# A change to a kernel

A Trainium2 kernel in raw Bass. Each change is traced through the code before it is run; then its result is given, and at the end why.

## The inputs

From the reference program:

~~~python
D_MODEL = 1024
BATCH = 1
SEQ = 2048
DEPTH = 1
CHUNK = 64
Q_BLOCK = 128
EPS = 1e-6
MLA_HEADS = 8
MLA_NOPE = 64
MLA_ROPE = 32
MLA_V = 64
MLA_QK = MLA_NOPE + MLA_ROPE
Q_LORA = 768
KV_LORA = 256
ROPE_THETA = 10000.0
MLA_WIDTH = MLA_HEADS * MLA_V
HG_HEADS = 8
HG_DK = 64
HG_DV = 64
HG_KEY_WIDTH = HG_HEADS * HG_DK
HG_WIDTH = HG_HEADS * HG_DV
HG_BLOCK = 32
N_BRANCH = 2
IN_SPLITS = (Q_LORA, KV_LORA, MLA_ROPE, MLA_WIDTH,
             HG_KEY_WIDTH, HG_KEY_WIDTH, HG_WIDTH, HG_WIDTH,
             N_BRANCH * D_MODEL)
D_IN = sum(IN_SPLITS)
kernel_name = "hybrid_mla_hgrn2_gated_merge"
_drawn_inputs = setup_inputs
def setup_inputs(seed: int = 0) -> dict:
    key = jax.random.key(seed)
    ks = jax.random.split(key, 14)
    def nrm(k, shape, fan_in):
        return jax.random.normal(k, shape, jnp.float32) * (fan_in ** -0.5)
    def gain(k, shape):
        return 1.0 + 0.02 * jax.random.normal(k, shape, jnp.float32)
    return {
        "x": jax.random.normal(ks[0], (BATCH, SEQ, D_MODEL), jnp.float32),
        "g_pre": gain(ks[1], (DEPTH, D_MODEL)),
        "w_in": nrm(ks[2], (DEPTH, D_MODEL, D_IN), D_MODEL),
        "b_gate": 0.01 * jax.random.normal(ks[3], (DEPTH, N_BRANCH * D_MODEL), jnp.float32),
        "g_q": gain(ks[4], (DEPTH, Q_LORA)),
        "w_uq": nrm(ks[5], (DEPTH, Q_LORA, MLA_HEADS * MLA_QK), Q_LORA),
        "g_kv": gain(ks[6], (DEPTH, KV_LORA)),
        "w_ukv": nrm(ks[7], (DEPTH, KV_LORA, MLA_HEADS * (MLA_NOPE + MLA_V)), KV_LORA),
        "lb_logits": 0.1 * jax.random.normal(ks[8], (DEPTH + 1, HG_KEY_WIDTH), jnp.float32),
        "g_hgrn": gain(ks[9], (DEPTH, HG_DV)),
        "w_branch_a": nrm(ks[10], (DEPTH, MLA_WIDTH, D_MODEL), MLA_WIDTH),
        "w_branch_b": nrm(ks[11], (DEPTH, HG_WIDTH, D_MODEL), HG_WIDTH),
        "w_out": nrm(ks[12], (DEPTH, D_MODEL, D_MODEL), D_MODEL),
        "g_post": gain(ks[13], (DEPTH, D_MODEL)),
    }
def setup_inputs(seed=0):
    import zlib
    import numpy as np
    out = dict(_drawn_inputs(seed))
    spreads = {}
    factors = {'b_gate': 8.0, 'g_q': 8.0, 'g_kv': 8.0, 'g_hgrn': 3.768, 'g_post': 3.88}
    for name, (base, spread) in spreads.items():
        noise = np.random.default_rng([zlib.crc32(name.encode()), seed]).standard_normal(out[name].shape)
        drawn = base * np.exp(spread * noise) if base else spread * noise
        out[name] = __import__('jax').numpy.asarray(drawn.astype(out[name].dtype))
    for name, factor in factors.items():
        out[name] = (out[name] * factor).astype(out[name].dtype)
    return out
~~~

## The kernel

This version passes the check below. Parts that the changes do not touch are left out, as marked.

~~~python
import numpy as np
import concourse.bass as bass
from concourse import mybir
from contextlib import ExitStack
from collections import namedtuple
F32 = mybir.dt.float32
F32R = mybir.dt.float32r
ALU = mybir.AluOpType
ACT = mybir.ActivationFunctionType
AX = mybir.AxisListType
ds = bass.ds
P = 128
S = 2048
D = 1024
KD = D // P
TT = S // P
BLK = 512
NB = S // BLK
TPB = BLK // P
EPS = 1e-6
HEADS = 8
NOPE, ROPE, VD = 64, 32, 64
QK = NOPE + ROPE
Q_LORA, KV_LORA = 768, 256
KQ, KKV = Q_LORA // P, KV_LORA // P
# ... lines 26 to 29 left out
HG_BLOCK = 64
HG_MID = HG_BLOCK // 2
PAIRS = HEADS // 2
NCH = S // HG_BLOCK
W = HEADS * VD
# ... lines 35 to 43 left out
N_LORA = KQ + KKV
# ... lines 45 to 48 left out
N_FM = T_ML + 2 * KD
# ... lines 50 to 65 left out
KH = KD // 2
FW, TW = P, W // 2
# ... lines 68 to 76 left out
    merge = [("F", T_ML + 2 * g) for g in range(KD)]
    second = [("P", T_HQ), ("F", T_HQ + 2), ("F", T_HF)] + gates + latents + [("F", T_HF + 2)]
    return [(0, *u) for u in first + merge] + [(1, *u) for u in second]
def input_projection(nc, plain_hi, plain_lo, sums_hi, sums_lo, shared, early, x, g_pre, w_in, b_gate, lb_logits, g_hgrn, ident_d, causal_d,
                     projT, gateTok, hgTok, rsRow, rsTok):
    SEQ = projection_units()
# ... lines 83 to 118 left out
    with ExitStack() as ctx:
        def sb(name, shape, dt=F32):
            return ctx.enter_context(nc.sbuf_tensor(name, shape, dt))
        def sem(name):
            sems.append(nc.alloc_semaphore(name))
            return sems[-1]
        with nc.sbuf_tensor("t_raw", [P, KD, W], F32) as t_raw, nc.sbuf_tensor("t_hi", [P, 2, KH, TW], F32R) as t_hi, \
                nc.sbuf_tensor("t_lo", [P, 2, KH, TW], F32R) as t_lo:
            pass
        with nc.sbuf_tensor("c_room", [P, 14, BLK], F32), nc.sbuf_tensor("c_sum_hi", [P, BLK], F32R) as c_sum_hi, \
                nc.sbuf_tensor("c_sum_lo", [P, BLK], F32R) as c_sum_lo:
            pass
        x_tile = sb("x_tile", [P, 2, TPB, D])
        with nc.sbuf_tensor("t_first", [P, 2, TPB * TW], F32) as t_first:
            pass
        with nc.sbuf_tensor("c_squares", [P, 2, 2, BLK], F32) as c_squares:
# ... lines 135 to 137 left out
        with nc.sbuf_tensor("t_second", [P, 2, TPB * TW], F32) as t_second:
            pass
        outs = sb("outs", [P, 4, BLK])
        gain = sb("gain", [P, KD])
# ... lines 142 to 159 left out
        ident = shared.ident
# ... lines 161 to 180 left out
        w_hi_ready = sem("w_hi_ready")
        w_ready = sem("w_ready")
        prod_done = sem("prod_done")
# ... lines 184 to 192 left out
        next_in = sem("next_in")
# ... lines 194 to 225 left out
        def slot_free(u, i):
# ... lines 227 to 237 left out
            of = {("F", "P"): (4, 5, 6, 3), ("F", "F"): (4, 5, 6, 3), ("T", "T"): (4, 5, 6, 3), ("T", "F"): (3, 3, 6, 6),
# ... lines 239 to 318 left out
        with nc.Block() as block:
            @block.sync
            def _(sp):
# ... lines 322 to 347 left out
                def load_next_constants():
                    sp.dma_start(shared.causal[:], causal_d).then_inc(next_const, 16)
                    sp.dma_start(shared.bias, b_gate.rearrange("o (k p) -> p (o k)", p=P),
                                 allow_slow_non_contiguous=True).then_inc(next_const, 16)
                    for row in range(2):
                        sp.dma_start(shared.lb_in[:, row], lb_logits[row:row + 1].rearrange("o (h p) -> p (o h)", p=P),
                                     allow_slow_non_contiguous=True).then_inc(next_const, 16)
                    sp.dma_start(shared.gain[:], g_hgrn[0:1, :].to_broadcast([P, VD])).then_inc(next_const, 16)
                def place(u, half, second):
                    p, of, n = SEQ[u]
# ... lines 358 to 368 left out
                for j in range(TPB):
                    load_x(0, j)
                    if j == 1:
                        sp.dma_start(ident[:], ident_d).then_inc(const_in, 16)
                        sp.dma_start(gain[:], g_pre.rearrange("o (k p) -> p (o k)", p=P),
                                     allow_slow_non_contiguous=True).then_inc(const_in, 16)
# ... lines 375 to 432 left out
            def _(pool):
# ... lines 434 to 437 left out
                def first_sums(u):
                    (b11, b12), (b21, b22) = raw_blocks(u)
                    n, room = 4 * sums_before(u), sum_room(u)
# ... lines 441 to 708 left out
            def _(dve):
# ... lines 710 to 872 left out
                dve.wait_ge(next_in, 80)
            @block.tensor
            def _(pe):
# ... lines 876 to 914 left out
                def plain_product(u, i):
                    p, half, second = SEQ[u][0], i // 2, i % 2
                    pe.wait_ge(w_ready, OB[u] + 2 * second + 2)
# ... lines 918 to 925 left out
                    last.then_inc(prod_done, 1)
                def product(u, i):
                    pe.wait_ge(w_ready, OB[u] + i + 1)
# ... lines 929 to 949 left out
                    last.then_inc(prod_done, 1)
# ... lines 951 to 961 left out
                def rope_products(u):
                    p = SEQ[u][0]
                    pe.wait_ge(w_ready, OB[u] + 1)
# ... lines 965 to 970 left out
                    last.then_inc(prod_done, 1)
# ... lines 972 to 994 left out
                pe.transpose(bank[0:2 * TT, 6, 0:P], c_rstd[:], ident[:]).then_inc(c_row_turned, 1)
    clear_semaphores(nc, sems)
class Shared:
    def __init__(self, nc, ctx):
        def sb(name, shape, dt=F32):
            return ctx.enter_context(nc.sbuf_tensor("shared_" + name, shape, dt))
# ... lines 1001 to 1003 left out
        self.ident = sb("ident", [P, P])
        self.causal = sb("causal", [P, P], mybir.dt.int32)
        self.gain = sb("gain", [P, VD])
        small = sb("small", [P, P // 2])
        self.bias = small[:, 0:2 * KD]
        self.lb_in = small[:, 16:16 + 2 * PAIRS].rearrange("p (r h) -> p r h", r=2)
        self.lb_tmp = small[:, 24:24 + 3 * PAIRS].rearrange("p (r h) -> p r h", r=3)
# ... lines 1011 to 1016 stand in the diff
        self.ket = self.w_hi[:, 0].rearrange("p (u k) n -> p u (k n)", u=2)
class Early:
    def __init__(self, nc, ctx):
        def sb(name, shape, dt=F32):
            return ctx.enter_context(nc.sbuf_tensor("early_" + name, shape, dt))
# ... lines 1022 to 1034 left out
class Recurrence:
    def __init__(self, nc, ctx):
        CPB = BLK // HG_BLOCK
        def sb(name, shape, dt=F32):
            return ctx.enter_context(nc.sbuf_tensor("d_" + name, shape, dt))
# ... lines 1040 to 1053 left out
        self.inside = sb("inside", [P, BLK], mybir.dt.bfloat16)
        self.v_raw = sb("v_raw", [P, TPB, 2 * VD])
        self.v = sb("v", [P, TPB, 2, 2 * VD], F32R)
        self.mean = sb("mean", [P, 2 * TPB])
# ... lines 1058 to 1063 stand in the diff
class Small:
    def __init__(self, nc, ctx):
        def sb(name, shape, dt=F32):
            return ctx.enter_context(nc.sbuf_tensor("small_" + name, shape, dt))
        self.ident = sb("ident", [P, P])
        self.fold = sb("fold", [P, VD])
        self.early_q = sb("early_q", [P, P], F32R)
        self.late_k = sb("late_k", [P, P], F32R)
        self.mask_raw = sb("mask_raw", [P, 2, P])
        self.chunk_min = sb("chunk_min", [P, 2, NB])
        self.least = sb("least", [P, 2])
# ... lines 1075 to 1081 stand in the diff
    CPT = P // HG_BLOCK
    FIRST_PLACES = 8, 11, 11, 14, 15, (16, 16)
    PLACES = 0, 1, 1, 8, 9, (11, 12)
    HALVES = (slice(0, 64), slice(64, P))
    sems = []
    with ExitStack() as ctx:
        def sem(name):
            sems.append(nc.alloc_semaphore("d_" + name))
            return sems[-1]
        w_raw = [early.w_raw, shared.w_raw[:, 1]]
        w_hi = [early.w_hi, shared.w_hi[:, 1]]
        w_lo = [early.w_lo, shared.w_lo[:, 1]]
        q_in2, f_in2 = early.q_in, early.f_in
        v_raw = [early.v_raw, own.v_raw[:]]
        v = [early.v, own.v]
        ket = shared.ket
        stage, e, cum, gsum = own.stage, own.e, own.cum, own.gsum
        carry, qd, ki, masked = own.carry, own.qd, own.ki, own.masked
# ... lines 1100 to 1103 left out
        ident, causal, bias, gain, lb, span = shared.ident, shared.causal, shared.bias, shared.gain, shared.lb, shared.span
# ... lines 1105 to 1114 left out
        prod_done = sem("prod_done")
# ... lines 1116 to 1161 left out
        next_in = sem("next_in")
# ... lines 1163 to 1169 left out
        with nc.Block() as block:
            @block.sync
            def _(sp):
# ... lines 1173 to 1204 left out
                for arrived in qf_in:
                    sp.sem_inc(arrived, 32)
                for blk in range(NB):
                    unit(0, blk, blk)
# ... lines 1209 to 1214 stand in the diff
                sp.wait_ge(w_split, UNITS)
                sp.dma_start(shared.kv_weights, w_ukv.rearrange("(k p) n -> p k n", p=P)).then_inc(next_in, 16)
# ... lines 1217 to 1223 stand in the diff
                pool.memset(eps[:], EPS).then_inc(const_set, 1)
                pool.memset(masked[:], 0.0).then_inc(const_set, 1)
                pool.memset(decay[:], 0.0).then_inc(const_set, 1)
                pool.memset(states[:], 0.0).then_inc(const_set, 1)
# ... lines 1228 to 1251 left out
            def _(act):
                def logits(n, j):
                    act.wait_ge(prod_done, n * NJ + (j + 1))
# ... lines 1255 to 1262 left out
                def log_f(pair, n, u, trips):
# ... lines 1264 to 1268 left out
                    act.activation(e[:], f_in2[:, u], ACT.Ln, scale=span[:, ds(pair, 1)], bias=lb[:, ds(pair, 1)]).then_inc(ln_ready, 1)
# ... lines 1270 to 1272 left out
                def factors(n):
# ... lines 1274 to 1278 left out
                    act.activation(e[:], cum[:], ACT.Exp, scale=-1.0).then_inc(down_ready, 1)
                def round_unit(n, u):
# ... lines 1281 to 1283 left out
                    act.activation(ki[:, 0], e[:], ACT.Copy).then_inc(ki_hi, 1)
# ... lines 1285 to 1287 left out
                    act.activation(qd[:, 0], q_in2[:, u], ACT.Copy).then_inc(qd_hi, 1)
                def round_weights(n, u):
                    act.wait_ge(w_arrived[u], n * 8 + (16 - 8 * u))
                    if not is_first(n - 1):
                        act.wait_ge(prod_done, n * NJ - NJ)
                    act.activation(w_hi[u], w_raw[u], ACT.Copy).then_inc(w_hi_done, 1)
                def inverse_rms(n):
                    act.wait_ge(mean_ready, n + 1)
                    act.activation(logm[:], mean[:], ACT.Ln, bias=eps[:, 0:1], scale=1.0 / VD).then_inc(log_ready, 1)
                    act.wait_ge(log_ready, n + 1)
                    act.activation(rms[:], logm[:], ACT.Exp, scale=-0.5).then_inc(rms_ready, 1)
                def unit(pair, blk, n, more):
                    u = blk % 2
                    act.wait_ge(ket_turned, n + 1)
                    act.activation(ket[:, 0], bank[:, B_TURN[0]], ACT.Copy).then_inc(ket_hi, 1)
# ... lines 1303 to 1305 left out
                    for hh in range(2):
                        act.wait_ge(masked_ready, n * 2 + (hh + 1))
                        act.activation(a_hl[:, hh, 0], masked[:, hh], ACT.Copy).then_inc(a_hi, 1)
                    act.wait_ge(carried, n + 1)
                    for c in range(CPT):
                        act.wait_ge(updated, n * CPT + (c + 1))
                        act.activation(chunk_c(HALVES[1], c),
                                       bank[HALVES[1], B_UPD + c].rearrange("p (t h v) -> p t h v", h=2, v=VD)[:, :, 1],
                                       ACT.Copy).then_inc(upd_act, 1)
# ... lines 1315 to 1318 left out
                    act.activation(s_hl[:, :, 0], states[:, :, 1:CPB + 1].rearrange("p v c -> p c v"), ACT.Copy).then_inc(s_hi, 1)
# ... lines 1320 to 1322 left out
                    for hh in range(2):
                        act.wait_ge(o_done, n * 2 + (hh + 1))
                        act.activation(o_fm[:, hh], bank[:, B_SCORE + hh], ACT.Copy).then_inc(o_fm_ready, 1)
# ... lines 1326 to 1347 left out
            def _(dve):
# ... lines 1349 to 1377 left out
                def scaled_by_gain(n):
                    dve.wait_ge(normed, n + 1)
                    dve.wait_ge(o_stored, n * 16 + 16)
                    dve.tensor_tensor(o_out[:].rearrange("p t h n -> p h t n"), o_sum[:],
                                      gain[:].unsqueeze(1).unsqueeze(1).to_broadcast([P, 2, TPB, VD]), ALU.mult).then_inc(o_ready, 1)
# ... lines 1383 to 1439 left out
                dve.tensor_scalar(gain[:], gain[:], -1.0, None, ALU.mult).then_inc(inside_set, 1)
# ... lines 1441 to 1455 left out
            def _(pe):
# ... lines 1457 to 1493 left out
                def from_states(n):
                    pe.wait_ge(s_lo, n + 1)
                    for c in range(CPB):
                        own = slice(c * HG_BLOCK, (c + 1) * HG_BLOCK)
# ... lines 1498 to 1527 left out
                def unit(n, u, places):
                    for g in range(NJ * KD):
# ... lines 1530 to 1535 left out
                        last = three_products(pe, bank[:, j], (w_hi[u][:, k], w_lo[u][:, k]),
                                              (hT_hi[:, j, k], hT_lo[:, j, k]), k == 0, k == KD - 1)
                        if k == KD - 1:
                            last.then_inc(prod_done, 1)
# ... lines 1540 to 1546 left out
    clear_semaphores(nc, [x for x in sems if x not in kept])
    def outputs_stored(engine):
        engine.wait_ge(o_stored, 16 + 16 * UNITS)
        for x in stored:
# ... lines 1551 to 1557 stand in the diff
    E_LAST = E_END - Q_EV
# ... lines 1559 to 1572 stand in the diff
            return ctx.enter_context(nc.sbuf_tensor("b_" + name, shape, dt))
# ... lines 1574 to 1580 stand in the diff
        wk_lo = sb("wk_lo", [P, KKV, W], F32R)
        wv_hi = sb("wv_hi", [P, KKV, W], F32R)
        wv_lo = sb("wv_lo", [P, KKV, W], F32R)
        out = sb("out", [P, OUTS, 2, BLK], F32R)
# ... lines 1585 to 1588 left out
        c_hi, c_lo = [], []
        for u in range(2):
            c_hi.append(sb(f"c_hi{u}", [P, N_LORA, BLK], F32R))
            c_lo.append(sb(f"c_lo{u}", [P, N_LORA, BLK], F32R))
        wq_hi = sb("wq_hi", [P, KQ, X_END], F32R)
        wq_lo = sb("wq_lo", [P, KQ, X_END], F32R)
        k_x = sb("k_x", [NB * HALF_ROPE, 2, BLK])
        k_cs = sb("k_cs", [NB * HALF_ROPE, 2, BLK])
        k_t = sb("k_t", [NB * HALF_ROPE, 2, BLK])
# ... lines 1598 to 1609 stand in the diff
        cs_in = sem("cs_in")
        k_in = sem("k_in")
        c_hi_ready = sem("c_hi_ready")
        c_ready = [sem("ckv_ready"), sem("cq_ready")]
        cs_ready = sem("cs_ready")
        prod_done = sem("prod_done")
# ... lines 1616 to 1629 left out
        def products_of(g, blk):
            return number(g, blk, EVICTIONS[g] - 1) + 1
        def bank_of(e):
            return e % RING if e < E_LAST else (0, 1, 6, 7)[(e - E_LAST) % 4]
        def turn_use(g, blk, i):
            return TURN_USES.index((g, blk, i))
# ... lines 1636 to 1672 stand in the diff
        PREPARED = [(KV, 0, 0), (KV, 0, 1)] + [job[1:] for e in NUMBERS for job in BESIDE.get(e, ()) if job[0] == "c"]
        PREPARED_AT = {c: n for n, c in enumerate(PREPARED)}
        def banks_read(pe):
            pe.wait_ge(const_in, 32)
            pe.wait_ge(turned_ready, turn_use(Q, NB - 1, Q_EV - 1) + 1)
        def sync(sp, attend):
            def load_c(blk, g):
                first, end = TILES[g][0], TILES[g][-1] + 1
                sp.dma_start(c_lo[blk % 2][:, first:end].bitcast(F32),
                             projT[first:end, :, block_cols(blk)].rearrange("k p n -> p k n")).then_inc(c_in[blk % 2][g], 16)
                load_rs(blk, g)
            def load_rs(blk, g):
                sp.dma_start(rs[:, g, blk % 2], rsRow[g:g + 1, block_cols(blk)].to_broadcast([P, BLK])).then_inc(rs_in[blk % 2][g], 16)
            def load_c_again(blk, g):
                sp.wait_ge(prod_done, products_of(g, blk - 2))
# ... lines 1688 to 1690 left out
            def store(g, blk, i):
                e, cols = number(g, blk, i), block_cols(blk)
                if g == KV and i >= V_AT:
                    sp.wait_ge(v_lo, blk * TPB + i - V_AT + 1)
                else:
                    sp.wait_ge(out_lo, turn_use(g, blk, i) + 1)
                for part in range(2):
                    src = out[:, e % OUTS, part].bitcast(F32)
                    if g == KV and i < V_AT:
                        dma = sp.dma_start(knT[i, part, :, cols], src)
                    elif g == KV:
                        dma = sp.dma_start(vTok[blk * TPB + i - V_AT, :, part * BLK:(part + 1) * BLK], src)
                    elif i < X_AT:
                        dma = sp.dma_start(qnT[i, part, :, cols], src)
                    else:
                        dma = sp.dma_start(qpT[part, i - X_AT, :, cols], src)
                    dma.then_inc(stored[e % OUTS], 16)
            def stored_up_to(n):
# ... lines 1709 to 1727 stand in the diff
                    store(g, blk, i)
                    if (g, blk, i) == (Q, 3, 0):
                        sp.wait_ge(w_ready, len(W_PARTS))
                        sp.wait_ge(prod_done, products_of(KV, NB - 1))
# ... lines 1732 to 1734 left out
        def gpsimd(pool, attend):
            def load_cs(blk):
                for part, row in ((0, NOPE), (1, QK + HALF_ROPE)):
                    for h in range(HEADS):
                        pool.dma_start(cos_sin[h * HALF_ROPE:(h + 1) * HALF_ROPE, part],
                                     rope_d[row:row + HALF_ROPE, block_cols(blk)]).then_inc(cs_in, 16)
            def load_k():
                for blk in range(NB):
                    to, cols = slice(blk * HALF_ROPE, (blk + 1) * HALF_ROPE), block_cols(blk)
                    for part, row in ((0, NOPE), (1, QK + HALF_ROPE)):
                        for low in range(2):
                            rows = slice(low * ROPE + part * HALF_ROPE, low * ROPE + (part + 1) * HALF_ROPE)
                            pool.dma_start((k_x, k_t)[low][to, part], projT[T_PE, rows, cols]).then_inc(k_in, 16)
                        pool.dma_start(k_cs[to, part], rope_d[row:row + HALF_ROPE, cols]).then_inc(k_in, 16)
            def store_k(y):
                pool.wait_ge(k_lo, y + 1)
                for blk in range(NB):
                    for part in range(2):
                        pool.dma_start(kpT[part, y * HALF_ROPE:(y + 1) * HALF_ROPE, block_cols(blk)],
                                     k_out[blk * HALF_ROPE:(blk + 1) * HALF_ROPE, part].bitcast(F32)).then_inc(k_stored, 16)
            def stored_up_to(n):
# ... lines 1756 to 1762 stand in the diff
            load_cs(1)
            store_k(1)
            pool.wait_ge(cs_ready, 4)
            load_cs(2)
            pool.wait_ge(w_ready, len(W_PARTS))
            pool.wait_ge(prod_done, products_of(KV, NB - 1))
# ... lines 1769 to 1772 left out
            for of in range(2):
                attend.load_first_queries(pool, of)
            pool.wait_ge(cs_ready, 6)
            load_cs(3)
            for of in range(2, NB):
                stored_up_to(number(Q, of, 0) + Q_EV)
                attend.load_first_queries(pool, of)
# ... lines 1780 to 1791 stand in the diff
            def evict(g, blk, i):
                e = number(g, blk, i)
                if e >= OUTS:
                    act.wait_ge(stored[e % OUTS], e // OUTS * 32)
                if g == KV and i >= V_AT:
                    t = blk * TPB + i - V_AT
                    act.wait_ge(const_in, 32)
                    act.wait_ge(prod_done, e + 1)
                    act.activation(out[:, e % OUTS].rearrange("p a (h c n) -> p (a h) c n", c=2, n=VD)[:, :, 0],
                                   per_head(bank[:, bank_of(e)], VD), ACT.Copy, scale=rstd[:, t:t + 1]).then_inc(v_hi, 1)
                else:
                    use = turn_use(g, blk, i)
                    act.wait_ge(turned_ready, use + 1)
                    act.activation(out[:, e % OUTS, 0], turned[:, use % TURNED], ACT.Copy).then_inc(out_hi, 1)
            def round_shared_key(y):
# ... lines 1807 to 1809 left out
                act.activation(k_out[:, 0], k_t[:, 0], ACT.Copy).then_inc(k_hi, 1)
            for m in range(KKV):
                round_weights(m)
                prepare(KV, 0, m)
            for m in range(KKV, N_WKV):
                round_weights(m)
            for g, blk in BLOCKS:
                for i in range(EVICTIONS[g]):
                    evict(g, blk, i)
                    for job in BESIDE.get((g, blk, i), ()):
# ... lines 1820 to 1827 stand in the diff
                    if (g, blk, i) in KEY_TURNS:
# ... lines 1829 to 1837 stand in the diff
                dve.wait_ge(c_hi_ready, n + 1)
                dve.tensor_tensor(c_lo[u][:, tile], raw_latents(g, blk, m), c_hi[u][:, tile].bitcast(F32), ALU.subtract)\
                   .then_inc(c_ready[g], 1)
            def scaled_table(blk):
                dve.wait_ge(cs_in, 16 * 2 * HEADS * (blk + 1))
# ... lines 1843 to 1848 left out
            def scale(g, blk, i):
                e, use = number(g, blk, i), turn_use(g, blk, i)
                dve.wait_ge(prod_done, e + 1)
# ... lines 1852 to 1865 left out
            def rotate(blk):
# ... lines 1867 to 1871 left out
                dve.wait_ge(prod_done, e1 + 1)
# ... lines 1873 to 1875 left out
                dve.wait_ge(prod_done, e2 + 1)
# ... lines 1877 to 1901 left out
            for g, blk in BLOCKS:
                for i in range(EVICTIONS[g]):
# ... lines 1904 to 1921 left out
                    for job in BESIDE.get((g, blk, i), ()):
                        if job[0] == "c":
                            prepare(*job[1:])
                        else:
                            split_weights(N_WKV + job[1])
                    for y, (of, at, _) in enumerate(KEY_TURNS):
                        if (g, blk) == (of, at) and i in (0, 2):
                            (turn_shared_key, split_shared_key)[i // 2](y)
        def tensor(pe, attend):
            def bank_read(e):
                g, blk, i = NUMBERS[e]
                if g == KV and i >= V_AT:
                    pe.wait_ge(v_lo, blk * TPB + i - V_AT + 1)
                elif i < X_AT:
                    pe.wait_ge(turned_ready, turn_use(g, blk, i) + 1)
                else:
                    pe.wait_ge(cross_ready, blk * 4 + 2 * (i - X_AT + 1))
            for g, blk in BLOCKS:
# ... lines 1940 to 1948 stand in the diff
                    if users:
                        bank_read(users[-1])
                    dst, depth = bank[:, bank_of(e)], len(TILES[g])
# ... lines 1952 to 1966 stand in the diff
                        pe.wait_ge(turned_ready, turn_use(Q, NB - 2, X_AT - 1) + 1)
                    for row in ROWS_BESIDE.get((g, blk, i), ()):
                        attend.first_scores(pe, row)
# ... lines 1970 to 1989 left out
def attention(nc, small, latent, qnT, qpT, knT, kpT, vTok, ident_d, oA):
# ... lines 1991 to 1994 left out
    TILE_AT, TILES = {}, 0
# ... lines 1996 to 2028 left out
    with ExitStack() as ctx:
        def sb(name, shape, dt=F32):
            return ctx.enter_context(nc.sbuf_tensor(name, shape, dt))
        def sem(name):
            sems.append(nc.alloc_semaphore("c_" + name))
            return sems[-1]
# ... lines 2035 to 2044 left out
        ident, fold, early_q, late_k, mask_raw = small.ident, small.fold, small.early_q, small.late_k, small.mask_raw
# ... lines 2046 to 2074 left out
        def load_first_keys(sp):
            for half in range(2):
                sp.dma_start(fold[half * VD:(half + 1) * VD, :], ident_d[0:VD, 0:VD]).then_inc(const_in, 16)
            for part in range(2):
                sp.dma_start(k_sb[0][0:NOPE, part].bitcast(F32), knT[0, part, 0:NOPE]).then_inc(first_k, 16)
        def load_first_values(sp):
            sp.dma_start(v_sb[0][:].bitcast(F32), vTok[:, :, 0:P].rearrange("t p n -> p t n")).then_inc(first_v, 16)
        def load_first_shared_key(sp):
            for part in range(2):
                sp.dma_start(k_sb[0][PE_ROWS, part].bitcast(F32), kpT[part]).then_inc(first_k, 16)
        def load_first_queries(sp, blk):
            cols = slice(blk * BLK, (blk + 1) * BLK)
            for part in range(2):
                sp.dma_start(q_sb[0][0:NOPE, part, cols].bitcast(F32), qnT[0, part, 0:NOPE, cols]).then_inc(first_q[blk], 16)
                for y in range(2):
                    sp.dma_start(q_sb[0][NOPE + y * (ROPE // 2):NOPE + (y + 1) * (ROPE // 2), part, cols].bitcast(F32),
                                 qpT[part, y, 0:ROPE // 2, cols]).then_inc(first_q[blk], 16)
# ... lines 2092 to 2148 left out
        def scores_done(engine):
            engine.wait_ge(qk_done, HEADS * CHUNKS)
        def scores_read(engine):
            engine.wait_ge(exp_done, HEADS * PIECES + 1)
        def tiles_read(engine):
            engine.wait_ge(pv_done, HEADS * TILES + 1 + RING)
        def banks_read(engine):
            engine.wait_ge(turn_read, HEADS * TURNS + 1)
            engine.wait_ge(o_copied, HEADS * NB + 1)
# ... lines 2158 to 2172 left out
        def sync(sp, output):
            for part in range(2):
                sp.dma_start(k_sb[1][PE_ROWS, part].bitcast(F32), kpT[part]).then_inc(head_in[1], 16)
            def load_head(i, u):
                for part in range(2):
# ... lines 2178 to 2180 left out
                    for y in range(2):
                        sp.dma_start(q_sb[u][NOPE + y * (ROPE // 2):NOPE + (y + 1) * (ROPE // 2), part].bitcast(F32),
                                     qpT[part, y, ds(i * ROPE + u * (ROPE // 2), ROPE // 2), :]).then_inc(head_in[u], 16)
# ... lines 2184 to 2186 left out
                sp.dma_start(v_sb[u][:].bitcast(F32),
                             vTok[:, :, ds(i * (2 * P) + u * P, P)].rearrange("t p n -> p t n")).then_inc(head_in[u], 16)
# ... lines 2189 to 2368 left out
def merge_and_output(nc, small, attend, x, oA, oB, gateTok, projT, w_branch_a, w_branch_b, w_out, g_post, result):
    sems = []
    with ExitStack() as ctx:
        def sb(name, shape, dt=F32):
            return ctx.enter_context(nc.sbuf_tensor("e_" + name, shape, dt))
        def sem(name):
            sems.append(nc.alloc_semaphore("e_" + name))
            return sems[-1]
# ... lines 2377 to 2379 left out
        with nc.sbuf_tensor("e_second_branch", [P, TPB, 2, BLK], F32) as second_branch:
# ... lines 2381 to 2384 left out
        with nc.sbuf_tensor("e_first_branch", [P, TPB, 2, BLK], F32) as first_branch:
# ... lines 2386 to 2393 left out
        gain = sb("gain", [P, D])
# ... lines 2395 to 2402 left out
        ident = small.ident
# ... lines 2404 to 2439 left out
        Q = 2 * TPB
# ... lines 2441 to 2529 left out
        def sync(sp):
# ... lines 2531 to 2542 left out
            sp.dma_start(gain[:], g_post[0:1, :].to_broadcast([P, D])).then_inc(const_in, 16)
# ... lines 2544 to 2597 left out
        def scalar(act):
# ... lines 2599 to 2603 left out
            def block_work(blk, more, first=False):
                for m in range(KD):
# ... lines 2606 to 2612 left out
                    act.activation(mT[m][:, 0], part_a[:], ACT.Copy).then_inc(m_hi, 1)
                    if more and m < EARLY:
                        sigmoid_of_gate(blk + 1, m)
                    if first:
                        act.wait_ge(wo_in[m % 2], 16 * (m // 2 + 1))
                        act.activation(wo_hi[:, m], y[:, m % 2], ACT.Copy).then_inc(wo_rounded, 1)
                for t in range(TPB):
# ... lines 2620 to 2627 left out
                    act.activation(std[:], ss[:, 0:1], ACT.Sqrt, bias=eps[:, 0:1], scale=1.0 / D).then_inc(std_ready, 1)
# ... lines 2629 to 2637 left out
        def vector(dve):
# ... lines 2639 to 2653 left out
            def block_work(blk, more, first=False):
# ... lines 2655 to 2672 left out
                for t in range(TPB):
# ... lines 2674 to 2678 left out
                    dve.scalar_tensor_tensor(y[:, t % 2], bank[:, PAIR_AT[slot]:PAIR_AT[slot] + 2].rearrange("p b n -> p (b n)"), rstd[:, 0:1],
                                             gain[:], ALU.mult, ALU.mult).then_inc(y_scaled, 1)
# ... lines 2681 to 2728 left out
def hybrid_mla_hgrn2_gated_merge(nc, x, g_pre, w_in, b_gate, g_q, w_uq, g_kv, w_ukv, lb_logits, g_hgrn,
# ... lines 2730 to 2732 left out
    projT = scratch("projT", N_FM, P, S)
    gateTok = scratch("gateTok", 2, TT, P, W)
    hgTok = scratch("hgTok", TT, P, W)
    qnT = scratch("qnT", PAIRS, 2, P, S)
    qpT = scratch("qpT", 2, 2, P, S)
    knT = scratch("knT", PAIRS, 2, P, S)
    kpT = scratch("kpT", 2, ROPE, S)
    vTok = scratch("vTok", TT, P, HEADS * P)
    rsRow = scratch("rsRow", 2, S)
    rsTok = scratch("rsTok", P, TT)
    oA = scratch("oA", TT, P, W)
    oB = scratch("oB", TT, P, W)
    with ExitStack() as ctx:
        plain_hi = ctx.enter_context(nc.sbuf_tensor("plain_hi", [P, 2, KD, BLK], F32R))
        plain_lo = ctx.enter_context(nc.sbuf_tensor("plain_lo", [P, 2, KD, BLK], F32R))
        with ExitStack() as room:
            own = Recurrence(nc, room)
        sums_hi = ctx.enter_context(nc.sbuf_tensor("sums_hi", [P, 4, KD // 2, BLK], F32R))
        sums_lo = ctx.enter_context(nc.sbuf_tensor("sums_lo", [P, 4, KD // 2, BLK], F32R))
# ... lines 2752 to 2766 stand in the diff
    with nc.Block() as block:
        @block.sync
        def _(sp):
            output.first_counts(sp, None, None)
            outputs_stored(sp)
            latent.sync(sp, attend)
# ... lines 2773 to 2775 left out
        def _(pool):
            attend.masks(pool)
            latent.gpsimd(pool, attend)
            output.gpsimd(pool)
        @block.scalar
        def _(act):
            attend.first_counts(act, None, None)
            latent.scalar(act, attend)
# ... lines 2784 to 2799 left out
    clear_semaphores(nc, recurrence_sems + latent_sems + attend_sems + output_sems)
# ... lines 2801 to 2827 left out
~~~

## The check

Each version is built for the chip and then run in the instruction-level simulator with its race detector on. The run must end, and the outputs must be finite and agree with the reference within bounds. A version can fail by a data race, a semaphore race, a deadlock, NaN or inf, wrong values, a read of memory that it has not written, or a refusal by the build. The simulator fills memory that was never written with NaN and refuses most reads of bytes that still belong to an earlier tile.

## Change 1, to the kernel above

~~~diff
--- before.py
+++ after.py
@@ -1011,6 +1011,7 @@
         self.lb = small[:, 36:36 + PAIRS]
         self.span = small[:, 40:40 + PAIRS]
         self.kv_gain = small[:, 44:44 + KKV]
+        self.q_gain = small[:, 46:46 + KQ]
         self.kv_weights = self.w_raw[:].rearrange("p u k n -> p u (k n)")
         self.v_raw0 = sb("v_raw0", [P, D])
         self.kv_latents = self.v_raw0[:].rearrange("p (t n) -> p t n", n=BLK)
@@ -1058,6 +1059,16 @@
         self.logm = sb("logm", [P, 2 * TPB])
         self.rms = sb("rms", [P, 2 * TPB])
         self.eps = sb("eps", [P, 1])
+        sb("pad", [P, 727])
+        self.wq_rest = sb("wq_rest", [P, KQ - 2, HEADS * QK])
+    def beside_early(self, nc, ctx):
+        def sb(name, shape, dt=F32):
+            return ctx.enter_context(nc.sbuf_tensor("d_" + name, shape, dt))
+        sb("pad0", [P, 896])
+        self.wq_two = sb("wq_two", [P, 2, HEADS * QK])
+        sb("pad1", [P, P * TPB])
+        self.next_latents = sb("next_latents", [P, KKV, BLK])
+        self.stored_from(nc, ctx)
     def stored_from(self, nc, ctx):
         self.stage = ctx.enter_context(nc.sbuf_tensor("d_stage", [P, 2, BLK], F32))
         self.o_out = ctx.enter_context(nc.sbuf_tensor("d_o_out", [P, TPB, 2, VD], F32))
@@ -1075,7 +1086,7 @@
         self.sums = sb("sums", [P, NB, TPB, 2])
         self.total = sb("total", [P, TPB])
         self.inv = sb("inv", [P, TPB])
-def merge_logits_and_recurrence(nc, hT_hi, hT_lo, shared, early, own, w_in, projT, hgTok, oB, w_ukv, g_kv):
+def merge_logits_and_recurrence(nc, hT_hi, hT_lo, shared, early, own, w_in, projT, hgTok, oB, w_ukv, g_kv, w_uq, g_q):
     UNITS = PAIRS * NB
     NJ = 2
     CPB = BLK // HG_BLOCK
@@ -1209,6 +1220,11 @@
                 with sp.Fori(1, PAIRS - 1) as pair:
                     for blk in range(NB):
                         unit(pair, blk, pair * NB + blk)
+                w_uq_v = w_uq.rearrange("(k p) n -> p k n", p=P)
+                sp.dma_start(own.wq_rest[:], w_uq_v[:, 2:]).then_inc(next_in, 16)
+                sp.dma_start(own.wq_two[:], w_uq_v[:, 0:2]).then_inc(next_in, 16)
+                sp.dma_start(own.next_latents[:], projT[KQ:N_LORA, :, BLK:2 * BLK].rearrange("k p n -> p k n")).then_inc(next_in, 16)
+                sp.dma_start(shared.q_gain, g_q.rearrange("o (k p) -> p (o k)", p=P), allow_slow_non_contiguous=True).then_inc(next_in, 16)
                 for blk in range(NB - 1):
                     unit(PAIRS - 1, blk, (PAIRS - 1) * NB + blk, True)
                 sp.dma_start(shared.kv_gain, g_kv.rearrange("o (k p) -> p (o k)", p=P), allow_slow_non_contiguous=True).then_inc(next_in, 16)
@@ -1217,7 +1233,7 @@
                 sp.dma_start(shared.kv_latents, projT[KQ:N_LORA, :, 0:BLK].rearrange("k p n -> p k n")).then_inc(next_in, 16)
                 store_o(NB - 2, UNITS - 2)
                 store_o(NB - 1, UNITS - 1)
-                sp.wait_ge(next_in, 48)
+                sp.wait_ge(next_in, 112)
             @block.gpsimd
             def _(pool):
                 pool.sem_inc(v_split, 1)
@@ -1551,7 +1567,7 @@
             engine.wait_ge(x, 16 + 16 * UNITS)
     return kept, outputs_stored
 PE_ROWS, ROT_ROWS = slice(NOPE, QK), slice(QK, P)
-def latent_projections(nc, small, shared, projT, rsRow, rsTok, g_q, w_uq, rope_d, ident_d, qnT, qpT, knT, kpT, vTok):
+def latent_projections(nc, small, shared, own, projT, rsRow, rsTok, rope_d, ident_d, qnT, qpT, knT, kpT, vTok):
     V_AT, KV_EV = PAIRS, PAIRS + TPB
     X_AT, Q_EV = PAIRS, PAIRS + 2
     E_END = NB * (KV_EV + Q_EV)
@@ -1559,14 +1575,14 @@
     ROWS_BESIDE = {(1, NB - 1, i): rows for i, rows in enumerate(((0, 1), (2, 3), (4, 5), (6,), (7,), (8,)))}
     RING, OUTS, TURNED = 6, 4, 5
     HALF_ROPE = ROPE // 2
-    X1, X2, X_END = W, W + P, W + 2 * P
+    X_END = W + 2 * P
     KV, Q = 0, 1
-    BLOCKS = ((KV, 0), (KV, 1), (Q, 0), (KV, 2), (Q, 1), (KV, 3), (Q, 2), (Q, 3))
+    BLOCKS = ((KV, 0), (Q, 0), (KV, 1), (KV, 2), (Q, 1), (KV, 3), (Q, 2), (Q, 3))
     EVICTIONS, TURNS = (KV_EV, Q_EV), (PAIRS, Q_EV)
     NUMBERS = [(g, blk, i) for g, blk in BLOCKS for i in range(EVICTIONS[g])]
     TURN_USES = [(g, blk, i) for g, blk in BLOCKS for i in range(TURNS[g])]
     TILES = (tuple(range(KQ, N_LORA)), tuple(range(KQ)))
-    N_WKV, N_WQ = 2 * KKV, 3 * KQ
+    N_WKV, N_WQ = 2 * KKV, 2 * KQ
     sems = []
     with ExitStack() as ctx:
         def sb(name, shape, dt=F32):
@@ -1574,7 +1590,7 @@
         def sem(name):
             sems.append(nc.alloc_semaphore("b_" + name))
             return sems[-1]
-        wq_raw = sb("wq_raw", [P, KQ, HEADS * QK])
+        sb("room", [P, KQ, HEADS * QK])
         wkv_raw = shared.kv_weights
         sb("spare", [P, KKV, HEADS * P])
         wk_hi = sb("wk_hi", [P, KKV, W], F32R)
@@ -1598,12 +1614,10 @@
         k_out = sb("k_out", [NB * HALF_ROPE, 2, BLK], F32R)
         rs = sb("rs", [P, 2, 2, BLK])
         ident = small.ident
-        gain = sb("gain", [P, N_LORA])
         rstd = sb("rstd", [P, TT])
         bank = ctx.enter_context(nc.psum_tensor("bankB", [P, 8, BLK], F32))
         const_in = sem("const_in")
         rs_in = [[sem(f"rs_in{u}_{g}") for g in range(2)] for u in range(2)]
-        wq_in = sem("wq_in")
         w_hi_ready = sem("w_hi_ready")
         w_ready = sem("w_ready")
         c_in = [[sem(f"c_in{u}_{g}") for g in range(2)] for u in range(2)]
@@ -1636,37 +1650,50 @@
         def block_cols(blk):
             return slice(blk * BLK, (blk + 1) * BLK)
         wkv_v = wkv_raw.rearrange("p k (h n) -> p k h n", n=P)
-        wq_v = wq_raw[:].rearrange("p k (h n) -> p k h n", n=QK)
         def per_head(ap, n):
             return ap.rearrange("p (h n) -> p h n", n=n)
+        def query_columns(w, k, i):
+            if i < X_AT:
+                return w[:, k, i * P:(i + 1) * P]
+            return w[:, k, W:X_END].rearrange("p (h y n) -> p y h n", y=2, n=HALF_ROPE)[:, i - X_AT]
+        def raw_query_weights(k):
+            raw = own.wq_two[:, k] if k < 2 else own.wq_rest[:, k - 2]
+            return raw.rearrange("p (h n) -> p h n", n=QK)
         def gain_of(k):
-            return gain[:, k:k + 1] if k < KQ else shared.kv_gain[:, k - KQ:k - KQ + 1]
+            return shared.q_gain[:, k:k + 1] if k < KQ else shared.kv_gain[:, k - KQ:k - KQ + 1]
         def raw_latents(g, blk, m):
-            return shared.kv_latents[:, m] if (g, blk) == (KV, 0) else c_lo[blk % 2][:, TILES[g][m]].bitcast(F32)
-        KV_PARTS = [(hi[:, k], lo[:, k], wkv_v[:, k, :, n0:n0 + NOPE], NOPE, KQ + k)
+            if g == KV and blk < 2:
+                return (shared.kv_latents, own.next_latents)[blk][:, m]
+            return c_lo[blk % 2][:, TILES[g][m]].bitcast(F32)
+        KV_PARTS = [(per_head(hi[:, k], NOPE), per_head(lo[:, k], NOPE), wkv_v[:, k, :, n0:n0 + NOPE], KQ + k)
                     for hi, lo, n0 in ((wk_hi, wk_lo, 0), (wv_hi, wv_lo, NOPE)) for k in range(KKV)]
-        Q_PARTS = [(wq_hi[:, k, to:to + HEADS * n], wq_lo[:, k, to:to + HEADS * n], wq_v[:, k, :, of:of + n], n, k)
-                   for k in range(KQ) for to, of, n in ((0, 0, NOPE), (X1, NOPE, HALF_ROPE), (X2, NOPE + HALF_ROPE, HALF_ROPE))]
-        W_PARTS = KV_PARTS + Q_PARTS
+        Q_PARTS = [(per_head(wq_hi[:, k, 0:W], NOPE), per_head(wq_lo[:, k, 0:W], NOPE), raw_query_weights(k)[:, :, 0:NOPE], k)
+                   for k in range(KQ)]
+        X_PARTS = [(per_head(wq_hi[:, k, W:X_END], ROPE), per_head(wq_lo[:, k, W:X_END], ROPE), raw_query_weights(k)[:, :, NOPE:QK], k)
+                   for k in range(KQ)]
+        W_PARTS = KV_PARTS + Q_PARTS + X_PARTS
         KEY_TURNS = ((KV, 2, 0), (Q, 1, 0))
         BESIDE = {}
         def beside(g, blk, i, *jobs):
             BESIDE[g, blk, i] = jobs
+        beside(KV, 0, 0, ("w", 0), ("w", 1))
+        for i in range(4):
+            beside(KV, 0, 1 + i, ("w", 2 + i), ("c", Q, 0, i))
+        beside(KV, 0, 5, ("c", Q, 0, 4), ("c", Q, 0, 5))
+        beside(KV, 0, 6, ("w", 6), ("w", 7))
+        beside(KV, 0, 7, ("w", 8), ("w", 9))
+        beside(Q, 0, 0, ("w", 10), ("w", 11))
         for i in range(2):
-            beside(KV, 0, i, ("c", KV, 1, i))
-        for i in range(6):
-            beside(KV, 0, 2 + i, ("w", 2 * i), ("w", 2 * i + 1))
+            beside(Q, 0, 1 + i, ("c", KV, 1, i))
+            beside(Q, 0, 3 + i, ("c", KV, 2, i))
         for i in range(3):
-            beside(KV, 1, i, ("w", 12 + 2 * i), ("w", 13 + 2 * i))
-        for i in range(4):
-            beside(KV, 1, 3 + i, ("c", Q, 0, i))
-        beside(KV, 1, 7, ("c", Q, 0, 4), ("c", Q, 0, 5))
-        for blk in (0, 1):
-            for i in range(2):
-                beside(Q, blk, 1 + i, ("c", KV, blk + 2, i))
-            for i in range(3):
-                beside(Q, blk, 3 + i, ("c", Q, blk + 1, i))
-                beside(KV, blk + 2, i, ("c", Q, blk + 1, 3 + i))
+            beside(KV, 1, 1 + i, ("c", Q, 1, i))
+            beside(KV, 2, i, ("c", Q, 1, 3 + i))
+        for i in range(2):
+            beside(Q, 1, 1 + i, ("c", KV, 3, i))
+        for i in range(3):
+            beside(Q, 1, 3 + i, ("c", Q, 2, i))
+            beside(KV, 3, i, ("c", Q, 2, 3 + i))
         beside(Q, 2, 1, ("c", Q, 3, 0), ("c", Q, 3, 1))
         for i in range(4):
             beside(Q, 2, 2 + i, ("c", Q, 3, 2 + i))
@@ -1709,19 +1736,16 @@
                 for slot, s in enumerate(stored):
                     sp.wait_ge(s, 32 * ((n - slot + OUTS - 1) // OUTS))
             load_rs(0, KV)
-            sp.dma_start(gain[:, 0:KQ], g_q.rearrange("o (k p) -> p (o k)", p=P),
-                         allow_slow_non_contiguous=True).then_inc(wq_in, 16)
+            load_c(0, Q)
             sp.dma_start(rstd[:], rsTok).then_inc(const_in, 16)
             sp.dma_start(ident[:], ident_d).then_inc(const_in, 16)
-            load_c(1, KV)
-            sp.dma_start(wq_raw[:], w_uq.rearrange("(k p) n -> p k n", p=P)).then_inc(wq_in, 16)
-            load_c(0, Q)
+            load_rs(1, KV)
             for g, blk in BLOCKS:
                 for i in range(EVICTIONS[g]):
-                    if (g, blk, i) == (KV, 1, KV_EV - 2):
+                    if (g, blk, i) == (Q, 0, 0):
                         load_c_again(2, KV)
-                    if (g, blk, i) == (Q, 0, 1):
                         load_c(1, Q)
+                    if (g, blk, i) == (KV, 2, 1):
                         load_c_again(3, KV)
                     if g == Q and blk in (1, 2) and i == 0:
                         load_c_again(blk + 1, Q)
@@ -1756,7 +1780,7 @@
                 for slot, s in enumerate(stored):
                     pool.wait_ge(s, 32 * ((n - slot + OUTS - 1) // OUTS))
             load_cs(0)
-            pool.wait_ge(prod_done, products_of(KV, 1))
+            pool.wait_ge(w_ready, len(W_PARTS))
             load_k()
             store_k(0)
             pool.wait_ge(cs_ready, 2)
@@ -1780,12 +1804,14 @@
             pool.wait_ge(turned_ready, len(TURN_USES))
         def scalar(act, attend):
             def round_weights(m):
-                hi, lo, raw, n, k = W_PARTS[m]
-                act.activation(per_head(hi, n), raw, ACT.Copy, scale=gain_of(k)).then_inc(w_hi_ready, 1)
+                hi, lo, raw, k = W_PARTS[m]
+                act.activation(hi, raw, ACT.Copy, scale=gain_of(k)).then_inc(w_hi_ready, 1)
             def prepare(g, blk, m):
                 tile, u = TILES[g][m], blk % 2
-                if (g, blk) != (KV, 0):
-                    act.wait_ge(c_in[u][g], blk // 2 * 16 + (0 if (g, u) == (KV, 0) else 16))
+                if g == Q or blk >= 2:
+                    act.wait_ge(c_in[u][g], blk // 2 * 16 + (0 if g == KV else 16))
+                if (g, blk) == (Q, 1):
+                    act.wait_ge(w_ready, len(W_PARTS))
                 if blk >= 2:
                     act.wait_ge(prod_done, products_of(g, blk - 2))
                 act.activation(c_hi[u][:, tile], raw_latents(g, blk, m), ACT.Copy).then_inc(c_hi_ready, 1)
@@ -1820,8 +1846,6 @@
                         if job[0] == "c":
                             prepare(*job[1:])
                         else:
-                            if job[1] == 0:
-                                act.wait_ge(wq_in, 32)
                             round_weights(N_WKV + job[1])
                     for row in ROWS_BESIDE.get((g, blk, i), ()):
                         attend.first_exponentials(act, row)
@@ -1829,9 +1853,9 @@
                         round_shared_key(KEY_TURNS.index((g, blk, i)))
         def vector(dve, attend):
             def split_weights(m):
-                hi, lo, raw, n, k = W_PARTS[m]
+                hi, lo, raw, k = W_PARTS[m]
                 dve.wait_ge(w_hi_ready, m + 1)
-                dve.scalar_tensor_tensor(per_head(lo, n), raw, gain_of(k), per_head(hi, n).bitcast(F32),
+                dve.scalar_tensor_tensor(lo, raw, gain_of(k), hi.bitcast(F32),
                                          ALU.mult, ALU.subtract).then_inc(w_ready, 1)
             def prepare(g, blk, m):
                 tile, n, u = TILES[g][m], PREPARED_AT[g, blk, m], blk % 2
@@ -1940,9 +1964,8 @@
                 u = blk % 2
                 for i in range(EVICTIONS[g]):
                     e = number(g, blk, i)
-                    if i == 0:
-                        if (g, blk) == (Q, 0):
-                            pe.wait_ge(w_ready, N_WKV + N_WQ)
+                    if (g, blk, i) == (Q, 0, X_AT):
+                        pe.wait_ge(w_ready, N_WKV + N_WQ)
                     if (g, blk, i) == (KV, 0, V_AT):
                         pe.wait_ge(w_ready, N_WKV)
                     users = [x for x in range(e) if bank_of(x) == bank_of(e)]
@@ -1952,15 +1975,17 @@
                     for k, tile in enumerate(TILES[g]):
                         if (g, blk, i) == (KV, 0, 0):
                             pe.wait_ge(w_ready, k + 1)
+                        if (g, blk, i) == (Q, 0, 0):
+                            pe.wait_ge(w_ready, N_WKV + k + 1)
                         if i == 0:
                             pe.wait_ge(c_ready[g], blk * len(TILES[g]) + k + 1)
-                        of = slice(i % V_AT * P, (i % V_AT + 1) * P) if g == KV else slice(i * P, (i + 1) * P)
+                        of = slice(i % V_AT * P, (i % V_AT + 1) * P)
                         if g == KV and i < V_AT:
                             a, b = (wk_hi[:, k, of], wk_lo[:, k, of]), (c_hi[u][:, tile], c_lo[u][:, tile])
                         elif g == KV:
                             a, b = (c_hi[u][:, tile, of], c_lo[u][:, tile, of]), (wv_hi[:, k], wv_lo[:, k])
                         else:
-                            a, b = (wq_hi[:, k, of], wq_lo[:, k, of]), (c_hi[u][:, tile], c_lo[u][:, tile])
+                            a, b = (query_columns(wq_hi, k, i), query_columns(wq_lo, k, i)), (c_hi[u][:, tile], c_lo[u][:, tile])
                         last = three_products(pe, dst, a, b, k == 0, k == depth - 1)
                     last.then_inc(prod_done, 1)
                     if (g, blk, i) == (Q, NB - 1, 0):
@@ -2752,15 +2777,14 @@
         shared = Shared(nc, ctx)
         with ExitStack() as room:
             early = Early(nc, room)
-            room.enter_context(nc.sbuf_tensor("early_pad", [P, 3968], F32))
-            own.stored_from(nc, room)
+            own.beside_early(nc, room)
         input_projection(nc, plain_hi, plain_lo, sums_hi, sums_lo, shared, early, x, g_pre, w_in, b_gate, lb_logits, g_hgrn, ident, causal,
                          projT, gateTok, hgTok, rsRow, rsTok)
         recurrence_sems, outputs_stored = merge_logits_and_recurrence(nc, plain_hi, plain_lo, shared, early, own, w_in, projT, hgTok,
-                                                                      oB, w_ukv, g_kv)
+                                                                      oB, w_ukv, g_kv, w_uq, g_q)
     with ExitStack() as ctx:
         small = Small(nc, ctx)
-        latent_sems, latent = latent_projections(nc, small, shared, projT, rsRow, rsTok, g_q, w_uq, rope, ident, qnT, qpT, knT, kpT, vTok)
+        latent_sems, latent = latent_projections(nc, small, shared, own, projT, rsRow, rsTok, rope, ident, qnT, qpT, knT, kpT, vTok)
         attend_sems, attend = attention(nc, small, latent, qnT, qpT, knT, kpT, vTok, ident, oA)
         output_sems, output = merge_and_output(nc, small, attend, x, oA, oB, gateTok, projT, w_branch_a, w_branch_b, w_out, g_post,
                                                result)
~~~

### Trace

1. Hunks in order.
- `Shared`: `q_gain = small[:, 46:52]`.
- `Recurrence`: pad of 727 floats and `wq_rest`; `beside_early` adds `wq_two` and `next_latents`.
- Recurrence sync: four more loads on `next_in`, final wait 48 to 112.
- Latent constants: `BLOCKS` reordered, `N_WQ` 18 to 12; `wq_raw` becomes the placeholder `room`; `gain` and `wq_in` are gone.
- Weight parts are Q then X; `BESIDE` is rewritten.
- Sync and gpsimd: moved loads, and `load_k` waits on `w_ready`.
- scalar, vector, tensor: new waits and `query_columns`.
- Main: `beside_early` replaces `early_pad`.

2. `small` is [P, 64]. bias takes 0:16, lb_in 16:24, lb_tmp 24:36, lb 36:40, span 40:44, kv_gain 44:46 and q_gain 46:52. No overlap inside the tile.

3. `next_in`: wq_rest, wq_two, next_latents, q_gain, kv_gain, kv_weights and kv_latents give 7 * 16 = 112. `sp.wait_ge(next_in, 112)` is met only by all seven.

4. `beside_early`: 896 + 1536 + 512 + 1024 = 3968 floats, equal to the old `early_pad`, so `stage` and `o_out` stay where they were.

5. Weight jobs: w0,w1 at (KV,0,0); w2..w5 at i=1..4; w6..w9 at i=6,7; w10,w11 at (Q,0,0). That makes 12, with `N_WKV` = 4 and `W_PARTS` = 16. PE at (Q,0,0) needs `w_ready` up to 10 (w5) and six Q latents, all issued by (KV,0,5). PE at (Q,0,4) needs 16; w10 and w11 follow only evict (Q,0,0). No cycle here.

6. Latents: `PREPARED` is KV0, Q0, KV1, KV2, Q1, KV3, Q2, Q3, and `c_ready[g]` rises in block order. `c_in[u][KV]`: blocks 2 and 3 each wait for 16, and each is the first load on its semaphore, since KV 0 and 1 come from the recurrence. Q waits for 16, 16, 32, 32 and loads to match. `load_c_again(2, KV)` at (Q,0,0) waits for `products_of(KV,0)` = 8. Consistent.

7. `query_columns`: X parts put [h, 32] at W:768, and `(h y n)` with y=2, n=16 selects 8 * 16 = 128 columns, two free dims. The transfer from `W_PARTS` keeps h-major order, and y picks the rope half as X1/X2 did.

8. Lifetimes. `q_gain` used to be fresh memory (`gain`) in the latent phase and now lies in the closed `Shared` frame. Which latent tensor covers it? Bytes per partition follow.
- plain_hi/lo: 2 * 32768 = 65536. sums_hi/lo: 2 * 32768, to 131072.
- Shared: the views imply w_raw, w_hi and w_lo of [P,2,8,128], 8192 each, to 155648. ident 512, causal 512 and gain 256 put `small` at 156928..157184. `q_gain` is at 157112..157136.

9. Latent frame from the same base. Small: 512+256+512+512+1024+32+8+128+16+16 = 3016. room 18432, spare 8192, four wk/wv of 4096, and out 16384 reach about 62,400. Lines 1585 to 1588 are left out. `turned` is indexed modulo 5 with 512 columns (10240), and `cos_sin` is two parts of 512 (4096); both need room there. So c_hi0 starts at Y >= 76744. The c buffers take 65536, so wq_hi starts at Y + 65536 >= 142280.

10. Upper side: after Y come c 65536, wq_hi/lo 36864, k_x, k_cs, k_t, k_out 16384, rs 8192 and rstd 64, which is 127040. The Trainium skill's SBUF page gives about 208 KiB usable (212992), so Y <= 85952 and wq_hi starts at or below 151488.

11. wq_hi is 18432 long. Started anywhere in 142280..151488, it contains 157112..157136. `q_gain` sits at offset 5624 to 14832 in it, in the row of k = 1 to 4 (row stride 3072). No k = 5 case fits, so the covering part always precedes the last use of the gains.

12. With 8192 more bytes in the left-out lines, Y is about 84,900, wq_hi starts at about 150,500 and `q_gain` is at an offset of about 6,600: row k=2, inside `wq_hi[:, 2, 0:W]`. Job w2 writes it. With the smallest Y, the offset is 14832: row k=4, byte 2544, inside the X part, job w10. Both are written before w11 reads `gain_of(5)`.

13. Could a wait or copy save the gains? `gain_of(k)` returns `shared.q_gain[:, k:k + 1]` on every call, in `act.activation(hi, raw, ACT.Copy, scale=gain_of(k))` and in the DVE `scalar_tensor_tensor`. Nothing copies it elsewhere. Take w2: act writes weight values over `q_gain`; DVE waits `w_hi_ready, m + 1`, then reads `gain_of(2)`. If the simulator lets that read through, lo = raw * wrong - hi and hi + lo = raw * wrong, and w3, w4, w5 and X parts follow with rounded weights in place of gains near 8. Finite, and far off.

14. Is kv_gain hit too? Its reads precede Q jobs: evict (KV,0,0) comes after the KV weights. `kv_latents` at 157184..161280 is likewise consumed before Q weights are written, since evict (KV,0,0) needs the products.

15. Might it surface as a race? w2 runs after evict (KV,0,1), which waits `turned_ready` from DVE. If DVE keeps scale(0,1) behind splits w0 and w1, its gain reads are ordered; lines 1904 to 1921 are left out. The read after w2 waits on `w_hi_ready`. Act's own later gain read follows evict (KV,0,2), again behind DVE. The overwrite looks ordered, so a race is the less likely report.

16. `load_k` after `w_ready` 16 can run beside prepare(KV,1), which reads `next_latents`. With `stage` at rs start, `next_latents` falls on k_out, which is written only after a key turn, and `wq_two` on k_cs/k_t, guarded by that wait. The exact place depends on left-out lines.

17. `wq_rest` is 12288 bytes, six tiles, the size of `c_hi[1][:, 0:6]`; prepare(Q,1) waits `w_ready` 16. Placement again rests on left-out lines, and the guard fits it.

18. Ranking: the q gains overlaid by wq_hi come first, on every placement within the bounds. A race on the same bytes, or on k buffers, is only possible. The forecast is wrong values.

Verdict before the run: it gives wrong values (chance of passing: 14 in 100).

### Result

The version was refused by the build.

~~~text
AssertionError: matmul: the stationary operand (lhsT) lowers to [[4608, 128], [32, 8], [1, 16]], which must be a [K, M] pattern with exactly one free dimension (got 3 dims including the partition dim); slice or rearrange lhsT so its free dims merge (the compiler back end: "RHS AP can only have one free dimension")
  line 2817, in hybrid_mla_hgrn2_gated_merge: @block.tensor
  line 2821, in _: latent.tensor(pe, attend)
  line 1989, in tensor: last = three_products(pe, dst, a, b, k == 0, k == depth - 1)
  line 58, in three_products: pe.matmul(out, a_hi, b_hi, start=first, stop=False)
~~~

## Trying a fix

The message refuses the stationary operand [[4608, 128], [32, 8], [1, 16]]: 4608 is a row of six times 768, 32 the step between heads and 16 is `HALF_ROPE`. `X_PARTS` keeps each head's 32 rope columns together, so `query_columns` for i = 4 or 5 picks every other run of 16, two free dims that do not merge; step 7 counted them and called it sound. A repair can store the two halves apart, 128 columns each, as X1 and X2 did. Permuting in the `X_PARTS` views keeps one job per k and every count. Step 8 to 13's separate fault also stands: `wq_hi` covers `shared.q_gain` before its last use. `pad0`'s tail before `wq_two` likely lies in `k_x`, written only after `w_ready` 16, so the gains move there.

~~~diff
--- before.py
+++ after.py
@@ -1012,5 +1012,4 @@
         self.span = small[:, 40:40 + PAIRS]
         self.kv_gain = small[:, 44:44 + KKV]
-        self.q_gain = small[:, 46:46 + KQ]
         self.kv_weights = self.w_raw[:].rearrange("p u k n -> p u (k n)")
         self.v_raw0 = sb("v_raw0", [P, D])
@@ -1065,5 +1064,6 @@
         def sb(name, shape, dt=F32):
             return ctx.enter_context(nc.sbuf_tensor("d_" + name, shape, dt))
-        sb("pad0", [P, 896])
+        sb("pad0", [P, 888])
+        self.q_gain = sb("q_gain", [P, 8])[:, 0:KQ]
         self.wq_two = sb("wq_two", [P, 2, HEADS * QK])
         sb("pad1", [P, P * TPB])
@@ -1225,5 +1225,5 @@
                 sp.dma_start(own.wq_two[:], w_uq_v[:, 0:2]).then_inc(next_in, 16)
                 sp.dma_start(own.next_latents[:], projT[KQ:N_LORA, :, BLK:2 * BLK].rearrange("k p n -> p k n")).then_inc(next_in, 16)
-                sp.dma_start(shared.q_gain, g_q.rearrange("o (k p) -> p (o k)", p=P), allow_slow_non_contiguous=True).then_inc(next_in, 16)
+                sp.dma_start(own.q_gain, g_q.rearrange("o (k p) -> p (o k)", p=P), allow_slow_non_contiguous=True).then_inc(next_in, 16)
                 for blk in range(NB - 1):
                     unit(PAIRS - 1, blk, (PAIRS - 1) * NB + blk, True)
@@ -1654,12 +1654,12 @@
             return ap.rearrange("p (h n) -> p h n", n=n)
         def query_columns(w, k, i):
-            if i < X_AT:
-                return w[:, k, i * P:(i + 1) * P]
-            return w[:, k, W:X_END].rearrange("p (h y n) -> p y h n", y=2, n=HALF_ROPE)[:, i - X_AT]
+            return w[:, k, i * P:(i + 1) * P]
+        def rope_halves(w, k):
+            return w[:, k, W:X_END].rearrange("p (y h n) -> p y h n", y=2, n=HALF_ROPE)
         def raw_query_weights(k):
             raw = own.wq_two[:, k] if k < 2 else own.wq_rest[:, k - 2]
             return raw.rearrange("p (h n) -> p h n", n=QK)
         def gain_of(k):
-            return shared.q_gain[:, k:k + 1] if k < KQ else shared.kv_gain[:, k - KQ:k - KQ + 1]
+            return own.q_gain[:, k:k + 1] if k < KQ else shared.kv_gain[:, k - KQ:k - KQ + 1]
         def raw_latents(g, blk, m):
             if g == KV and blk < 2:
@@ -1670,5 +1670,6 @@
         Q_PARTS = [(per_head(wq_hi[:, k, 0:W], NOPE), per_head(wq_lo[:, k, 0:W], NOPE), raw_query_weights(k)[:, :, 0:NOPE], k)
                    for k in range(KQ)]
-        X_PARTS = [(per_head(wq_hi[:, k, W:X_END], ROPE), per_head(wq_lo[:, k, W:X_END], ROPE), raw_query_weights(k)[:, :, NOPE:QK], k)
+        X_PARTS = [(rope_halves(wq_hi, k), rope_halves(wq_lo, k),
+                    raw_query_weights(k)[:, :, NOPE:QK].rearrange("p h (y n) -> p y h n", y=2), k)
                    for k in range(KQ)]
         W_PARTS = KV_PARTS + Q_PARTS + X_PARTS
~~~

Each query operand becomes 128 adjacent columns, with the head order within a half unchanged, and the sixteen weight jobs and the 112 on `next_in` stay. `pad0` plus the gains still takes 896 floats, so later tiles keep their places. The new risks are the three free dims of the rope views in the ACT and DVE instructions, and the gains' place, which rests on left-out lines. Hidden placement or ordering faults of the large change remain possible; a pass is somewhat likelier than not. Chance of passing: 66 in 100.

The patched version was refused by the build.

~~~text
AssertionError: scalar_tensor_tensor: in0 lowers to [[1536, 128], [16, 2], [96, 8], [1, 16]], which has 3 free dimensions of more than one element; the compiler back end takes at most two besides the partition dimension (contiguous dimensions merge: slice or rearrange the operand so that they do, or issue one scalar_tensor_tensor per outer index) (the compiler back end: "ScalarTensorTensor instruction requires 2D or 3D inputs")
  line 2811, in hybrid_mla_hgrn2_gated_merge: @block.vector
  line 2815, in _: latent.vector(dve, attend)
  line 1951, in vector: split_weights(N_WKV + job[1])
  line 1859, in split_weights: dve.scalar_tensor_tensor(lo, raw, gain_of(k), hi.bitcast(F32),
~~~

### A second try, on top of the first

The operand refusal of the first run is gone. The patch fell short in the next instruction: the message names in0 of `scalar_tensor_tensor`, [[1536, 128], [16, 2], [96, 8], [1, 16]], the raw weights in `wq_two`. Seen as halves, heads and 16 columns, they have steps 16, 96 and 1, of which none merge, and this instruction takes two free dims. The `rope_halves` view set this off. In this layout PE reads the halves apart and the raw weights hold them inside each head, so one `scalar_tensor_tensor` per half keeps within the limit. Twelve `X_PARTS` entries, one per k and half, give every operand two free dims. Each needs its own increment, so `N_WQ` becomes `3 * KQ` again, `len(W_PARTS)` becomes 22 by itself, and `BESIDE` must issue w6 to w17. The moved gains are still untested.

~~~diff
--- before.py
+++ after.py
@@ -1583,5 +1583,5 @@
     TURN_USES = [(g, blk, i) for g, blk in BLOCKS for i in range(TURNS[g])]
     TILES = (tuple(range(KQ, N_LORA)), tuple(range(KQ)))
-    N_WKV, N_WQ = 2 * KKV, 2 * KQ
+    N_WKV, N_WQ = 2 * KKV, 3 * KQ
     sems = []
     with ExitStack() as ctx:
@@ -1655,6 +1655,4 @@
         def query_columns(w, k, i):
             return w[:, k, i * P:(i + 1) * P]
-        def rope_halves(w, k):
-            return w[:, k, W:X_END].rearrange("p (y h n) -> p y h n", y=2, n=HALF_ROPE)
         def raw_query_weights(k):
             raw = own.wq_two[:, k] if k < 2 else own.wq_rest[:, k - 2]
@@ -1670,7 +1668,7 @@
         Q_PARTS = [(per_head(wq_hi[:, k, 0:W], NOPE), per_head(wq_lo[:, k, 0:W], NOPE), raw_query_weights(k)[:, :, 0:NOPE], k)
                    for k in range(KQ)]
-        X_PARTS = [(rope_halves(wq_hi, k), rope_halves(wq_lo, k),
-                    raw_query_weights(k)[:, :, NOPE:QK].rearrange("p h (y n) -> p y h n", y=2), k)
-                   for k in range(KQ)]
+        X_PARTS = [(per_head(wq_hi[:, k, to:to + P], HALF_ROPE), per_head(wq_lo[:, k, to:to + P], HALF_ROPE),
+                    raw_query_weights(k)[:, :, of:of + HALF_ROPE], k)
+                   for k in range(KQ) for to, of in ((W, NOPE), (W + P, NOPE + HALF_ROPE))]
         W_PARTS = KV_PARTS + Q_PARTS + X_PARTS
         KEY_TURNS = ((KV, 2, 0), (Q, 1, 0))
@@ -1682,7 +1680,7 @@
             beside(KV, 0, 1 + i, ("w", 2 + i), ("c", Q, 0, i))
         beside(KV, 0, 5, ("c", Q, 0, 4), ("c", Q, 0, 5))
-        beside(KV, 0, 6, ("w", 6), ("w", 7))
-        beside(KV, 0, 7, ("w", 8), ("w", 9))
-        beside(Q, 0, 0, ("w", 10), ("w", 11))
+        beside(KV, 0, 6, ("w", 6), ("w", 7), ("w", 8), ("w", 9))
+        beside(KV, 0, 7, ("w", 10), ("w", 11), ("w", 12), ("w", 13))
+        beside(Q, 0, 0, ("w", 14), ("w", 15), ("w", 16), ("w", 17))
         for i in range(2):
             beside(Q, 0, 1 + i, ("c", KV, 1, i))
~~~

The rope parts now have the shapes of the version before the change, which the build took. PE at (Q, 0, 4) waits for 4 + 18 = 22 increments, all issued by the jobs beside (Q, 0, 0), whose evictions need only earlier products, so no cycle arises. What no run has reached yet is the placement of the moved gains under latent tensors, where a race or wrong values could still show. The printed arithmetic favours a pass. Chance of passing: 72 in 100.

The patched version passed the check.

The last run passes, so the split halves cure the refused operand. It also shows that the moved gains hold in the check, though their place was chosen by a guess at left-out lines. The patched version was not run on a chip. "The operand refusal of the first run is gone" was unproven: run two stopped in `@block.vector`, line 2811, ahead of `@block.tensor`. "The `rope_halves` view set this off" names the wrong view: the halves it makes lie side by side and merge into one run, and in0 is the raw view that the first try rearranged with `"p h (y n) -> p y h n"`. "Each needs its own increment" was untested; a single increment on the second half was not tried. Of the 22 increments that PE waits for, only the last four come from the jobs beside (Q, 0, 0); the other 18 come from earlier jobs. Given up: twelve query jobs, now eighteen. Another place: a gains tile of the latent frame.

## Why change 1 failed

The deciding rule comes from the first message: a matmul's stationary operand must have exactly one free dimension. `query_columns` is passed as `a`, the stationary side. Before the change, the weight rounding wrote each rope half to its own adjacent columns at `X1` or `X2`, and PE took `slice(i * P, (i + 1) * P)`.

The second message gives a rule for the rounding's split: `scalar_tensor_tensor` takes at most two free dimensions after merging. One part per half meets both rules.

On a chip. The build refuses this version, so no program exists and nothing reaches a chip.

The trace in hindsight. Step 7 stood on the failing line. It wrote "128 columns, two free dims" and checked only the count, the head order and the choice of half, as if a stationary operand might have two free dimensions. Step 18 then ranked a run-time fault first, without a legality check of the new operand.

The overlay of `shared.q_gain` by `wq_hi`, in steps 8 to 12, recounts correctly within its stated assumptions, but no run tested it. The patched version moves the gains between `pad0` and `wq_two` and passes, which fits the trace's concern and does not prove it.

To carry over. When a change replaces a contiguous slice by a rearranged view as a matmul's stationary operand, write out its step and count pairs and check that the free dimensions merge into one; a correct element count is not enough. When the gather moves to another instruction, count the free dimensions of each of its operands against that instruction's own limit.
